# A change to a kernel

A Trainium2 kernel in Tile. Each change is traced through the code before it is run; then its result is given, and at the end why.

## The inputs

From the reference program:

~~~python
D_MODEL = 2048
BATCH = 1
SEQ = 256
DEPTH = 2
CHUNK = 64
EPS = 1e-6
NEG_INF = -1e30
ROPE_THETA = 500000.0
N_HEADS_A = 8
HEAD_DIM = 128
ROT_DIM = HEAD_DIM // 4
N_IDX_HEADS = 8
IDX_DIM = 64
IDX_ROT_DIM = IDX_DIM // 4
TOPK_MAX = 256
Q_BLOCK = 128
WIDTH_A = N_HEADS_A * HEAD_DIM
WIDTH_B = D_MODEL // 4
SSM_GROUP = 16
N_SSM_GROUPS = WIDTH_B // SSM_GROUP
SSM_STATE = 64
WIDTH_C = D_MODEL // 4
POOL_WINDOWS = (2, 4, 8, 16)
POOL_GROUP = WIDTH_C // 4
N_BRANCH = 3
D_FF = 5504
CONV_WIDTH = 3
Q_W = WIDTH_A
K_W = HEAD_DIM
V_W = HEAD_DIM
QI_W = N_IDX_HEADS * IDX_DIM
KI_W = IDX_DIM
WI_W = N_IDX_HEADS
U_W = WIDTH_B
P_W = WIDTH_C
IN_SPLITS = (Q_W, Q_W + K_W, Q_W + K_W + V_W, Q_W + K_W + V_W + QI_W,
             Q_W + K_W + V_W + QI_W + KI_W, Q_W + K_W + V_W + QI_W + KI_W + WI_W,
             Q_W + K_W + V_W + QI_W + KI_W + WI_W + U_W)
D_IN = Q_W + K_W + V_W + QI_W + KI_W + WI_W + U_W + P_W
kernel_name = "chunk_causal_hybrid_dsa_s5_pool_convffn"
~~~

The reference program's inputs, by name, type and shape:

~~~text
x: float32 [1, 256, 2048]
c: float32 [1, 2048]
positions: int32 [1, 256]
w_ada: float32 [2, 2048, 12288]
b_ada: float32 [2, 12288]
g_norm1: float32 [2, 2048]
g_norm2: float32 [2, 2048]
w_in: float32 [2, 2048, 2888]
g_q: float32 [2, 128]
g_k: float32 [2, 128]
a_re: float32 [2, 32, 64]
a_im: float32 [2, 32, 64]
b_re: float32 [2, 32, 64, 16]
b_im: float32 [2, 32, 64, 16]
c_re: float32 [2, 32, 16, 64]
c_im: float32 [2, 32, 16, 64]
d_skip: float32 [2, 512]
log_dt: float32 [2, 32]
w_glu: float32 [2, 512, 512]
w_pool: float32 [2, 4, 128, 128]
pool_scale: float32 [2, 512]
p_a: float32 [2, 1024, 2048]
p_b: float32 [2, 512, 2048]
p_c: float32 [2, 512, 2048]
w_gate: float32 [2, 3, 2048, 2048]
b_gate: float32 [2, 3, 2048]
w_out: float32 [2, 2048, 2048]
w_up: float32 [2, 2048, 11008]
conv_w: float32 [2, 3, 5504]
conv_b: float32 [2, 5504]
w_down: float32 [2, 5504, 2048]
~~~

## The kernel

This version passes the check below. Parts that the changes do not touch are left out, as marked.

~~~python
import math
from contextlib import ExitStack
from types import SimpleNamespace
import numpy as np
import concourse.bass as bass
import concourse.tile as tile
from concourse import mybir
F32 = mybir.dt.float32
F32R = mybir.dt.float32r
I32 = mybir.dt.int32
AF = mybir.ActivationFunctionType
OP = mybir.AluOpType
AX = mybir.AxisListType
PSUM = bass.MemoryType.PSUM
DEPTH = 2
D = 2048
T = 256
KT = D // 128
H = 8
HI = 8
DI = 64
WB = 512
DFF = 5504
FT = DFF // 128
FA = 22
TOPK = 64
EPS = 1e-6
NEG = -1e30
MARK = -3e38
OFF = -2e38
SCALE = 128 ** -0.5
WINDOWS = (2, 4, 8, 16)
KVW = 64 + 8 + 128 + 128
SLOT = 1024
NRAW, NHI, NLO, NADA, APRE = 4, 4, 3, 4, 4
FREE = "free"
_P, _Q = {}, {}
# ... lines 38 to 44 left out
PW = sum(w for _, w in _P.values())
QW = sum(w for _, w in _Q.values())
C_ID, C_ONE, C_FREQ, C_POOL, C_SEL = 0, 128, 256, 272, 336
CW = 337
def _parts(value, bits, n):
    out, rest = [], value
    for _ in range(n - 1):
        e = math.floor(math.log2(abs(rest)))
        q = 2.0 ** (e - bits + 1)
        p = math.floor(rest / q) * q
        out.append(p)
        rest -= p
    return out + [float(np.float32(rest))]
FREQ = (500000.0 ** (-np.arange(16) * (2.0 / 32))).astype(np.float32)
PIO2 = _parts(math.pi / 2, 12, 4)
LN2 = _parts(math.log(2.0), 14, 2)
MAGIC = 1.5 * 2.0 ** 23
FIRST = 48
ADA_PLAN = ((0, 18), (8, 34), (18, 50), (30, 66), (48, 66), (140, 128), (204, 160), (296, 192), (460, 296), (580, 320), (670, 356), (770, 384))
ADA = [(0, [(1, t), (0, t)], 2 if t < 4 else 4, True) for t in (0, 2, 4, 8, 12)]
# ... lines 65 to 70 left out
EARLY = ("oa", "big8", "qiT", "u", "m2k0", "m2k1", "pt0", "pt1")
class Unit:
    def __init__(self, nk, rhs, evac, after=None, full=False):
        self.nk, self.rhs, self.evac, self.full = nk, rhs, evac, full
        self.cnt, self.ps, self.bank = 0, None, None
        self.after, self.before = after, False
        if after:
            after.before = True
class Pools:
    def __init__(self, early, late):
        self.early, self.late = early, late
    def tile(self, shape, dtype, name, tag, bufs=1):
        pool = self.early if tag in EARLY else self.late
        return pool.tile(shape, dtype, name=name, tag=tag, bufs=bufs)
class Kernel:
    def __init__(self, ctx, tc, a):
        self.tc, self.nc, self.a = tc, tc.nc, a
        nc = self.nc
        self.cpool = ctx.enter_context(tc.tile_pool(name="cpool", bufs=1))
        self.spool = ctx.enter_context(tc.tile_pool(name="spool", bufs=1))
        self.hpool = ctx.enter_context(tc.tile_pool(name="hpool", bufs=1))
        self.epool = ctx.enter_context(tc.tile_pool(name="epool", bufs=1))
        self.psum = ctx.enter_context(tc.tile_pool(name="psum", bufs=1, space=PSUM))
        self.slots = []
# ... lines 95 to 100 left out
        self.raw, self.hi, self.lo = {}, {}, {}
        self.slot_no = 0
        self.ada_tiles, self.ada_next, self.ada_on_pe = {}, 0, True
        dpool = ctx.enter_context(tc.tile_pool(name="dpool", bufs=1, space=bass.MemoryType.DRAM))
        self.x_save = dpool.tile([128, KT, T], F32, name="x_save")
        ctx.enter_context(tc.manual_schedule())
    @staticmethod
    def size(ap):
        n = 1
        for s in ap.shape[1:]:
            n *= s
        return n
    def tt(self, out, a, b, op):
        self.credit -= 0.069 + 1.04e-3 * self.size(out)
        self.nc.vector.tensor_tensor(out, a, b, op=op)
    def stt(self, out, a, s, b, op0, op1):
        self.credit -= (0.069 if isinstance(s, float) else 0.13) + 1.04e-3 * self.size(out)
        self.nc.vector.scalar_tensor_tensor(out, a, s, b, op0=op0, op1=op1)
    def ts(self, out, a, s1, s2, op0, op1=None):
        self.credit -= 0.069 + 0.7e-3 * self.size(out)
        if op1 is None:
            self.nc.vector.tensor_scalar(out, a, s1, None, op0=op0)
        else:
            self.nc.vector.tensor_scalar(out, a, s1, s2, op0=op0, op1=op1)
    def vcopy(self, out, a):
        self.credit -= 0.069 + 0.7e-3 * self.size(out)
        self.nc.vector.tensor_copy(out, a)
    def act(self, out, a, func, bias=0.0, scale=1.0, accum_out=None):
        self.acredit -= 0.2 + 0.833e-3 * self.size(out)
        if accum_out is None:
            self.nc.scalar.activation(out, a, func, bias=bias, scale=scale)
        else:
            self.nc.scalar.activation(out, a, func, bias=bias, scale=scale, accum_out=accum_out)
    def mm(self, out, lhsT, rhs, start=True, stop=True):
        self.nc.tensor.matmul(out, lhsT, rhs, start=start, stop=stop)
    def spawn(self, gen, provides=(), low=False):
        (self.low if low else self.tasks).append((gen, provides))
    def spawn_evac(self, gen):
        self.fresh.append(gen)
    def step_evacs(self):
        for g in list(self.evacs):
            try:
                next(g)
            except StopIteration:
                self.evacs.remove(g)
        self.evacs += self.fresh
        self.fresh = []
    def step_task(self, t, force=False):
        while force or (self.credit > 0 and self.acredit > -1.0):
            try:
                if next(t[0]) is None:
                    return
            except StopIteration:
                (self.tasks if t in self.tasks else self.low).remove(t)
                return
    def step(self):
        self.step_evacs()
        for t in list(self.low):
            self.step_task(t, force=self.ada_on_pe)
        for t in list(self.tasks):
            self.step_task(t)
    def require(self, *keys):
        for key in keys:
            n = 0
            while key not in self.done:
                self.step_evacs()
                for t in self.tasks + self.low:
                    if key[0] in t[1] or n > 20:
                        self.step_task(t, force=True)
                n += 1
                assert n < 1000, key
    def finish(self):
        self.slot_no += 10000
        while self.tasks or self.low or self.evacs or self.fresh:
            self.step_evacs()
            for t in self.tasks + self.low:
                self.step_task(t, force=True)
        self.slot_no -= 10000
    def wait_for(self, *keys):
        for key in keys:
            while key not in self.done:
                yield None
    def bank(self):
        i = self.banks.pop(0)
        return i, self.psum.tile([128, 512], F32, name=f"b{i}", tag=f"b{i}")
    def take_bank(self, left=None):
        while len(self.banks) <= (self.left if left is None else left):
            yield None
        return self.bank()
    def free_bank(self, i):
        if i is not None:
            self.banks.append(i)
    def mm_bank(self):
        n = 0
        while not self.banks:
            self.step_evacs()
            n += 1
            if n > 20:
                for t in self.tasks:
                    self.step_task(t, force=True)
            assert n < 1000
        return self.bank()
    def freeing(self, gen, banks):
        for v in gen:
            if v == FREE:
                self.banks += banks
                banks = []
            else:
                yield v
        self.banks += banks
    def fold(self, ps, tile):
        if ps.shape[1] == T:
            return ps
        x = tile()
        self.act(x, ps[:, T:], AF.Copy)
        yield None
        self.tt(x, x, ps[:, :T], OP.add)
        yield FREE
        yield None
        return x
    def add_scaled(self, x, ps, scale):
        for i in range(ps.shape[1] // T):
            self.stt(x, ps[:, i * T:(i + 1) * T], scale, x, OP.mult, OP.add)
    def fold_tile(self, tag, bufs):
        return lambda: self.epool.tile([128, T], F32, name="fo", tag=tag, bufs=bufs)
    def stream(self, slots, pre=None):
        n = len(self.slots)
        for src, emit in slots:
            self.slots.append(SimpleNamespace(src=src, w=src.shape[1], emit=emit, pre=pre))
            pre = None
        return n
    def block_slots(self, src, blocks):
        assert src.shape[0] == -(-len(blocks) // 8)
        parts = [blocks[i:i + 8] for i in range(0, len(blocks), 8)]
        return [(src[p, :, :len(bl) * 128], self.block_emitter(bl)) for p, bl in enumerate(parts)]
    def stream_blocks(self, src, blocks, pre=None):
        return self.stream(self.block_slots(src, blocks), pre)
    def block_emitter(self, bl):
        def emit(hi, lo):
            for j, (u, k) in enumerate(bl):
                self.block(u, k, hi[:, j * 128:(j + 1) * 128], lo[:, j * 128:(j + 1) * 128])
        return emit
    def block(self, u, k, hi, lo):
        x = u.rhs(k)
        first, last = u.cnt == 0, u.cnt == u.nk - 1
        u.cnt += 1
        if first:
            if u.after:
                ps = u.after.bank[1]
            else:
                u.bank = self.mm_bank()
                ps = u.bank[1]
            u.ps = ps if u.full else ps[:, T:] if u.after else ps[:, :T]
        ps = u.ps
        if u.full:
            self.nc.tensor.matmul(ps, hi, x, start=first, stop=False, skip_group_check=True)
            self.nc.tensor.matmul(ps[:, T:], lo, x[:, :T], start=False, stop=last, skip_group_check=True)
            if last:
                self.spawn_evac(self.freeing(u.evac(ps), [u.bank[0]]))
            return
        ops = [(hi, x[:, :T]), (lo, x[:, :T]), (hi, x[:, T:])]
        if not first:
            ops.reverse()
        shared = bool(u.after or u.before)
        for i, (w, r) in enumerate(ops):
            self.nc.tensor.matmul(ps, w, r, start=first and i == 0 and not u.after,
                                  stop=last and i == 2 and not u.before, skip_group_check=shared)
        if last:
            self.spawn_evac(self.freeing(u.evac(ps), [] if u.before else [(u.after or u).bank[0]]))
    def fetch(self, s):
        if s < len(self.slots):
            o = self.slots[s]
            self.raw[s] = self.spool.tile([128, SLOT], F32, name="raw", tag="raw", bufs=NRAW)
            self.nc.sync.dma_start(self.raw[s][:, :o.w], o.src)
    def make_hi(self, s):
        if s < len(self.slots):
            o = self.slots[s]
            self.hi[s] = self.spool.tile([128, SLOT], F32R, name="whi", tag="whi", bufs=NHI)
            self.act(self.hi[s][:, :o.w], self.raw[s][:, :o.w], AF.Copy)
    def make_lo(self, s):
        if s < len(self.slots):
            o = self.slots[s]
            self.lo[s] = self.spool.tile([128, SLOT], F32R, name="wlo", tag="wlo", bufs=NLO)
            self.tt(self.lo[s][:, :o.w], self.raw.pop(s)[:, :o.w], self.hi[s][:, :o.w].bitcast(F32), OP.subtract)
            self.fetch(s + NRAW)
    def run_stream(self):
        n = len(self.slots)
        for s in range(n):
# ... lines 289 to 291 left out
            self.make_lo(s + NLO - 1)
            if o.pre:
                o.pre()
            o.emit(self.hi.pop(s), self.lo.pop(s))
            self.credit = max(min(self.credit + 2.6 * o.w / SLOT, 2.0), -2.0)
# ... lines 297 to 299 left out
    def start_stream(self):
        for s in range(NHI - 1):
            self.make_hi(s)
        for s in range(NLO - 1):
            self.make_lo(s)
    def exp(self, pool, out, x, w):
        tmp = pool.tile([128, 6, w], F32, name="ftmp", tag="prod")
# ... lines 307 to 335 left out
    def sincos(self, pool, sin, cos, x, w):
        tmp = pool.tile([128, 7, w], F32, name="ftmp", tag="prod")
# ... lines 338 to 386 left out
    def ada_fetch(self, upto):
        while self.ada_next < upto:
            i = self.ada_next
            pool, bufs = self.ada_ring if i < 64 and i % (NADA + APRE) < APRE else (self.cpool, NADA)
            t = pool.tile([128, 1024], F32, name="adaw", tag="adaw", bufs=bufs)
            self.nc.sync.dma_start(t, self.a["w_ada"][i])
            self.ada_tiles[i] = t
            self.ada_next += 1
    def ada_group(self, i0, l, chunks, wt, on_pe, ahead, last):
        def mine(i, n):
            self.ada_fetch(min(i + n, last))
            return [self.ada_tiles.pop(i + j) for j in range(n)]
        m = len(chunks)
# ... lines 400 to 415 left out
        else:
            for g in range(m):
                acc = self.cpool.tile([128, 512], F32, name="acc", tag="acc", bufs=1)
# ... lines 419 to 442 left out
        acc = self.cpool.tile([128, 512], F32, name="acc", tag="acc", bufs=1)
# ... lines 444 to 457 left out
    def ada_columns(self, acc, wt):
        b, ps = yield from self.take_bank()
        for j in range(wt):
            self.nc.tensor.transpose(ps[:, j * 128:(j + 1) * 128], acc[:, j * 128:(j + 1) * 128], self.ident)
        yield None
        return b, ps[:, :128 * wt].rearrange("p (j s) -> p j s", j=wt)
    def ada_done(self, l, part, t, x):
        n = x.shape[1]
        ts = slice(16 * part + t, 16 * part + t + n)
        self.tt(self.mod[l][:, ts], x, self.vec(l, "b_ada")[:, ts], OP.add)
        self.done |= {("mod", l, part, t + j) for j in range(n)}
    def ada_task(self, lo, hi, ahead, last):
        i = sum(2 * wt * len(chunks) for _, chunks, wt, _ in ADA[:lo])
        for l, chunks, wt, on_pe in ADA[lo:hi]:
            yield from self.ada_group(i, l, chunks, wt, on_pe, ahead, last)
            i += 2 * wt * len(chunks)
    def ada_early(self, n):
        return n > np.interp(self.slot_no, *zip(*ADA_PLAN))
    def load_lvecs(self, l):
        self.lvecs = self.cpool.tile([128, QW], F32, name="lvecs", tag="lvecs", bufs=1)
        self.nc.scalar.dma_start(self.lvecs, self.a["lvecs"][l])
    def need_mod(self, l, part):
        self.slot_no += 10000
        self.require(*[("mod", l, part, t) for t in range(KT)])
        self.slot_no -= 10000
    def vec(self, l, name):
        if name in _P:
            o, w = _P[name]
            return self.vecs[:, l, o:o + w]
        o, w = _Q[name]
        return self.lvecs[:, o:o + w]
    def sq_acc(self, x, n):
        sq = self.epool.tile([128, T], F32, name="sq", tag="sq", bufs=3)
        self.act(sq, x, AF.Square)
        yield None
        if n == 0:
            self.sqa = self.cpool.tile([128, T], F32, name="sqa", tag="sqa", bufs=1)
            self.vcopy(self.sqa, sq)
        elif n < KT - 1:
            self.tt(self.sqa, self.sqa, sq, OP.add)
        else:
            self.sql = sq
    def rstd_row(self):
        b, ps = self.mm_bank()
        for i, x in enumerate((self.sqa, self.sql)):
            for j in range(2):
                self.nc.tensor.matmul(ps[:, 256 + j:257 + j], x[:, j * 128:(j + 1) * 128], self.ones[:, :1],
                                      start=i + j == 0, stop=i + j == 2, skip_group_check=True)
        v = self.cpool.tile([128, 2], F32, name="rv", tag="rv", bufs=2)
        self.ts(v, ps[:, 256:258], 1.0 / D, EPS, OP.mult, OP.add)
        self.rsqrt(v, v, 2)
        for j in range(2):
            self.mm(ps[:, j * 128:(j + 1) * 128], v[:, j:j + 1].to_broadcast([128, 128]), self.ident)
        return b, ps
    def rsqrt(self, out, v, w):
        self.nc.gpsimd.tensor_tensor(out, v, self.mhalf.to_broadcast([128, w]), op=OP.pow)
    def norm(self, l, which, x):
        b, ps = self.rstd_row()
        rs = self.epool.tile([128, T], F32, name="rs", tag="rs", bufs=1)
        self.act(rs, ps[:, :T], AF.Copy)
        sh, sc = (0, 1) if which == 1 else (3, 4)
        self.hn = SimpleNamespace(
            l=l, x=x, rs=rs, first=(b, ps[:, :T]), sh=sh, sc=sc, n=0, gain=self.vec(l, "g1" if which == 1 else "g2"),
            g=self.cpool.tile([128, KT], F32, name="gsc", tag="gsc", bufs=2),
            h=self.hpool.tile([128, KT, 2 * T], F32R, name="h", tag="h", bufs=1))
    def hrhs(self, k):
        o = self.hn
        while o.n < min(k + 4, KT):
# ... lines 526 to 534 left out
            ts = [self.epool.tile([128, T], F32, name="nt", tag="nt", bufs=3) for _ in ks]
# ... lines 536 to 546 left out
    def wide_slots(self, src, unit):
        npc, _, per, w = src.shape
        return [(src[p].rearrange("p k w -> p (k w)"), self.wide_emitter(unit, p * per, per, w)) for p in range(npc)]
    def wide_emitter(self, unit, k0, n, w):
        per = 4 if unit.acc else KT
        def emit(hi, lo):
            if k0 % per == 0:
                unit.banks, unit.ps = zip(*[self.mm_bank() for _ in range(2)])
            for i in range(n):
                k = k0 + i
                x = self.hrhs(k)
                wh, wl = hi[:, i * w:(i + 1) * w], lo[:, i * w:(i + 1) * w]
                for t in range(2):
                    ps = unit.ps[t][:, :w]
                    xh = x[:, t * 128:(t + 1) * 128]
                    xl = x[:, T + t * 128:T + (t + 1) * 128]
                    self.mm(ps, xh, wh, start=k % per == 0, stop=False)
                    self.mm(ps, xh, wl, start=False, stop=False)
                    self.mm(ps, xl, wh, start=False, stop=k % per == per - 1)
            if (k0 + n) % per == 0:
                if unit.acc:
                    self.spawn_evac(self.partial(unit, k0 // per, unit.ps, unit.banks, w))
                else:
                    self.spawn_evac(unit.evac(unit.ps, unit.banks))
        return emit
    def partial(self, unit, c, ps, banks, w):
        for t in range(2):
            self.add_up(unit.acc[t][:, :w], ps[t][:, :w], c)
            self.free_bank(banks[t])
        if c == 3:
            yield from unit.evac(unit.acc, (None, None))
    def add_up(self, acc, ps, c):
        if c:
            self.tt(acc, acc, ps, OP.add)
        else:
            self.act(acc, ps, AF.Copy)
    def rope(self, x, nh, half, t):
        c, s = (self.cosq, self.sinq) if half == 16 else (self.cosi, self.sini)
        w = 2 * half
        pa = self.mx.tile([128, nh, w], F32, name="ra", tag="ra", bufs=1)
        pb = self.mx.tile([128, nh, w], F32, name="rb", tag="rb", bufs=1)
        def bc(tab, lo, hi):
            return tab[:, t, lo:hi].unsqueeze(1).to_broadcast([128, nh, hi - lo])
        self.tt(pa, x[:, :, 0:w], bc(c, 0, w), OP.mult)
        self.tt(pb[:, :, 0:half], x[:, :, half:w], bc(s, 0, half), OP.mult)
        self.tt(pb[:, :, half:w], x[:, :, 0:half], bc(s, half, w), OP.mult)
        self.tt(x[:, :, 0:w], pa, pb, OP.add)
    def evac_qi(self, ps, banks):
        st = self.st
        st.qiT = self.mx.tile([128, 4, T], F32, name="qiT", tag="qiT")
        xs = []
        for t in range(2):
            x = self.mx.tile([128, 8, DI], F32, name="qi", tag=f"m2k{t}")
# ... lines 600 to 614 left out
    def evac_kv(self, ps, banks):
        st = self.st
        mx = self.mx
        st.kT = mx.tile([128, T], F32, name="kT", tag="kT")
        st.kiT = mx.tile([128, T], F32, name="kiT", tag="kiT")
        st.v = mx.tile([128, 2, 128], F32, name="v", tag="v")
        st.wi = mx.tile([128, 2, HI], F32, name="wi", tag="wi")
        k = mx.tile([128, 2, 128], F32, name="k", tag="k")
        ki = mx.tile([128, 2, 2, DI], F32, name="ki", tag="ki")
        ss = mx.tile([128, 2], F32, name="ssk", tag="ssk")
# ... lines 625 to 649 left out
    def evac_q(self, c):
        def gen(ps, banks):
            st = self.st
            yield from self.wait_for(("q", st.l, 0) if c else ("qi", st.l))
            if c == 0:
                st.qT = self.mx.tile([128, H, T], F32, name="qT", tag="big8")
            ss = self.mx.tile([128, 2, 4], F32, name="ssq", tag="ssq", bufs=2)
            xs = []
            for t in range(2):
                x = self.mx.tile([128, 4, 128], F32, name="q", tag=f"m2k{t}")
# ... lines 660 to 682 left out
    def index_task(self, t):
        st, mx = self.st, self.mx
        l = st.l
        yield from self.wait_for(("qi", l), ("kv", l))
        nk = 128 * (t + 1)
        per = 512 // nk
        sc = mx.tile([128, nk], F32, name="isc", tag=f"isc{t}")
        order = [h for r in range(2) for h in range(r, HI, 2)]
        for g in range(HI // per):
# ... lines 692 to 699 left out
            rl = mx.tile([128, 512], F32, name="rl", tag=f"pt{t}")
# ... lines 701 to 712 left out
        wk = [mx.tile([128, nk], F32, name="wk", tag=f"wk{i}{t}") for i in range(2)]
        m8 = mx.tile([128, 8], F32, name="m8", tag=f"m8{t}")
# ... lines 715 to 724 left out
        st.bias[t] = sc
        self.done.add(("idx", l, t))
    def attention_task(self, part):
        st, mx, l = self.st, self.mx, self.st.l
# ... lines 729 to 731 left out
        if st.oa is None:
            st.oa = mx.tile([128, H, 2 * T], F32R, name="oa", tag="oa")
        for t in range(2):
# ... lines 735 to 737 left out
            for g in range(part, H // per, 2):
# ... lines 739 to 745 left out
                lg = mx.tile([128, per, nk], F32, name="lg", tag=f"m2k{part}")
                mxv = mx.tile([128, 3, per], F32, name="mxv", tag=f"mxv{part}")
# ... lines 748 to 762 left out
                pt = mx.tile([128, t + 1, per, 128], F32, name="pt", tag=f"pt{part}")
# ... lines 764 to 785 left out
    def evac_copy(self, name, j, dst, tag, c=None):
        def gen(ps):
            if getattr(self.st, dst, None) is None:
                setattr(self.st, dst, self.mx.tile([128, 4, T], F32, name=dst, tag=tag))
            x = getattr(self.st, dst)[:, j]
            if ps.shape[1] == T:
                self.add_up(x, ps, c)
            else:
                yield from self.fold(ps, lambda: x)
            if c in (None, 3):
                self.done.add((name, self.st.l, j))
            return
            yield
        return gen
    def move_p(self):
        st = self.st
        yield from self.wait_for(("qk", st.l, 0), ("qk", st.l, 1), *[("pa", st.l, j) for j in range(4)])
        st.p = self.mx.tile([128, 4, T], F32, name="p", tag="qiT")
        for j in range(4):
            self.act(st.p[:, j], st.pa[:, j], AF.Copy)
            self.done.add(("p", st.l, j))
        yield 1
    def s5_prepare(self, l, mx):
        st = self.p5 = SimpleNamespace()
        def t(name, w=16):
            pool = self.cpool if name in ("r", "sn", "cs", "nsn") else mx
            return pool.tile([128, w], F32, name=name, tag="s_" + name, bufs=1)
        cp = [mx.tile([128, 16, 32], F32, name="cp", tag="cp", bufs=2) for _ in range(2)]
# ... lines 814 to 824 left out
        st.r, st.sn, st.cs = r, sn, cs
        st.nsn = t("nsn", 128)
        self.ts(st.nsn, sn, -1.0, None, OP.mult)
        st.e0 = self.cpool.tile([128, 16, 2, 16], F32, name="e0", tag="e0", bufs=1)
        u1 = mx.tile([128, 16, 8], F32, name="e0a", tag="e0a")
# ... lines 830 to 841 left out
        are, aim = self.vec(l, "a_re"), self.vec(l, "a_im")
# ... lines 843 to 860 left out
        st.cc = self.cpool.tile([128, 2, 16, 32], F32, name="cc", tag="cc", bufs=1)
        tmp = mx.tile([128, 16, 32], F32, name="ctmp", tag="e0t")
# ... lines 863 to 873 left out
    def s5_tables(self, pair):
        p5 = self.p5
        tbs = [self.mx.tile([128, 2, T], F32, name="tb", tag="tb", bufs=2) for _ in pair]
        prs = self.mx.tile([128, 2, 2, 128], F32, name="pr", tag="prod", bufs=2)
# ... lines 878 to 890 left out
    def s5_task(self):
        st, mx, l = self.st, self.mx, self.st.l
        yield from self.wait_for(("p5", l))
        p5 = self.p5
        for j in range(4):
            bp = mx.tile([128, 2, 128], F32, name="bp", tag="bp", bufs=2)
            self.nc.gpsimd.dma_start(bp, self.a["b_ssm"][l, :, j])
            yb, yp = yield from self.take_bank()
            for i0 in (0, 2):
# ... lines 900 to 902 left out
                for i in (i0, i0 + 1):
                    b, ps = yield from self.take_bank()
                    bus.append((b, ps.rearrange("p (c t) -> p c t", c=2)))
                for c in range(2):
                    for i, (b, bu) in zip((i0, i0 + 1), bus):
# ... lines 908 to 910 left out
                for i, tb, (b, bu) in zip((i0, i0 + 1), tbs, bus):
                    p = mx.tile([128, 4, T], F32, name="prod", tag="prod", bufs=2)
                    ps.append(p)
                    self.tt(p[:, 0:2], bu, tb[:, 0:2], OP.mult)
                    self.tt(p[:, 2:4], bu, tb[:, ::-1], OP.mult)
# ... lines 916 to 928 left out
                    yield 1
                for n, (ci, qi) in enumerate(((0, 0), (0, 1), (1, 3), (1, 2))):
                    for i, p in zip((i0, i0 + 1), ps):
                        self.mm(yp[32 * i:32 * i + 32, :T], p5.cc[:, ci, 4 * j + i, :], p[:, qi], start=n == 0,
# ... lines 933 to 935 left out
            g, g2 = (self.epool.tile([128, T], F32, name="yt", tag="sq", bufs=3) for _ in range(2))
# ... lines 937 to 947 left out
        st.yh = mx.tile([128, 4, 2 * T], F32R, name="yh", tag="big8")
        yield from self.split([(st.u[:, j], st.yh[:, j, :T], st.yh[:, j, T:], None) for j in range(4)])
        self.done.add(("y", l))
    def split(self, parts):
        for i in range(len(parts) + 1):
            if i < len(parts):
                x, hi, _, _ = parts[i]
                self.act(hi, x, AF.Copy)
            if i > 0:
                x, hi, lo, key = parts[i - 1]
                self.tt(lo, x, hi.bitcast(F32), OP.subtract)
                if key:
                    self.done.add(key)
                yield 1
    def evac_glu(self, n):
        def gen(ps):
            st = self.st
            if n == 0:
                st.ob = self.mx.tile([128, 4, 2 * T], F32R, name="ob", tag="oa")
            t = self.epool.tile([128, T], F32, name="e1", tag=("sq", "nt")[n % 2], bufs=3)
            self.act(t, ps, AF.Tanh, scale=0.25)
            yield None
            self.stt(st.u[:, n], t, 1.0, st.u[:, n], OP.add, OP.mult)
            self.act(st.ob[:, n, :T], st.u[:, n], AF.Copy, scale=0.25)
            yield None
            self.stt(st.ob[:, n, T:], st.u[:, n], 0.25, st.ob[:, n, :T].bitcast(F32), OP.mult, OP.subtract)
            self.done.add(("ob", st.l, n))
        return gen
    def pool_task(self):
        st, mx, l = self.st, self.mx, self.st.l
        wps = []
        for g, win in enumerate(WINDOWS):
            yield from self.wait_for(("p", l, g))
            wps.append(mx.tile([128, 128], F32, name="wp", tag="wp", bufs=4))
# ... lines 982 to 984 left out
            while m < win:
                nx = self.epool.tile([128, T], F32, name="pw", tag="nt", bufs=3)
# ... lines 987 to 997 left out
        st.oc = mx.tile([128, 4, 2 * T], F32R, name="oc", tag="big8")
        pss = []
        for g in range(4):
            if g % 2 == 0:
                b, ps = yield from self.take_bank()
            pss.append((b, ps[:, g % 2 * T:][:, :T]))
            self.mm(pss[g][1], wps[g], st.p[:, g])
        yield None
        sc = self.vec(l, "pool_scale")
        for g, (_, ps) in enumerate(pss):
            self.act(st.oc[:, g, :T], ps, AF.Copy, scale=sc[:, g:g + 1])
        yield None
        for g, (b, ps) in enumerate(pss):
            self.stt(st.oc[:, g, T:], ps, sc[:, g:g + 1], st.oc[:, g, :T].bitcast(F32), OP.mult, OP.subtract)
            if g % 2:
                self.free_bank(b)
        self.done.add(("oc", l))
    def evac_gate(self, br, n):
        def gen(ps):
            st = self.st
            if br == 2:
                t = st.m[:, n]
            elif br == 1 and 8 <= n < 12:
                if n == 8:
                    st.th4 = self.mx.tile([128, 4, T], F32, name="th4", tag="qiT")
                t = st.th[br, n] = st.th4[:, n - 8]
            else:
                t = st.th[br, n] = self.epool.tile([128, T], F32, name="th", tag="th", bufs=8)
            x = yield from self.fold(ps, lambda: t)
            self.act(t, x, AF.Tanh, bias=st.bgh[:, 16 * br + n:16 * br + n + 1], scale=0.5)
            self.done.add(("th", st.l, br, n))
        return gen
    def evac_proj(self, br, n):
        def gen(ps):
            st = self.st
            x = yield from self.fold(ps, self.fold_tile("nt", 3))
            yield from self.wait_for(("th", st.l, br, n))
            if br == 2:
                self.stt(st.m[:, n], st.m[:, n], 1.0, x, OP.add, OP.mult)
            else:
                th = st.th.pop((br, n))
                self.stt(th, th, 1.0, x, OP.add, OP.mult)
                self.tt(st.m[:, n], st.m[:, n], th, OP.add)
            self.done.add(("m", br, st.l, n))
        return gen
    def layer(self, l):
        a = self.a
        st = SimpleNamespace(l=l, th={}, u=None, p=None, oa=None, bias={})
        hrhs = self.hrhs
        def start_mixer():
            if l > 0:
                self.require(*[("x", l - 1, n) for n in range(KT)])
                self.load_lvecs(l)
                self.norm(l, 1, self.x)
            self.left = 0
            self.st = st
        def open_mixer():
# ... lines 1055 to 1060 left out
            self.mx.late = self.mxs.enter_context(self.tc.tile_pool(name=f"mb{l}", bufs=1))
            if l == 0:
                self.spawn(self.move_p(), ("p",))
            st.bgh = self.mx.tile([128, 48], F32, name="bgh", tag="bgh")
            self.ts(st.bgh, self.vec(l, "b_gate"), 0.5, None, OP.mult)
            self.spawn(self.pool_task(), ("oc",))
            for t in range(2):
                self.spawn(self.index_task(t), ("idx", "qk"))
            for part in range(2):
                self.spawn(self.attention_task(part), ("oa", "lg", "oc"))
            self.spawn(self.s5_task(), ("y",))
        u_order = [(j, k) for k in range(KT) for j in range(4)]
        def narrow(c, name, acc):
            units = []
            for j in range(4):
                units.append(Unit(4, hrhs, self.evac_copy(name, j, acc, "u", c), after=units[-1] if j % 2 else None))
            src = a["w_u" if name == "u" else "w_p"][l, 2 * c:2 * c + 2]
            return self.block_slots(src, [(units[j], k) for j, k in u_order[16 * c:16 * c + 16]])
        def start_layer():
            start_mixer()
            part = self.mx.tile([128, 4, 2, 512], F32, name="part", tag="oa")
            for i in range(3):
                wide[i].acc = [part[:, i, t] for t in range(2)]
            wide[3].acc = [self.mx.tile([128, 512], F32, name="part", tag=f"pt{t}") for t in range(2)]
            st.pa = part[:, 3].rearrange("p t (j q) -> p (t j) q", q=T)
        wide = [SimpleNamespace(evac=e, acc=l == 0)
                for e in (self.evac_q(0), self.evac_q(1), self.evac_qi, self.evac_kv)]
        sq0, sq1, si, sk = (self.wide_slots(a[n][l], u) for n, u in zip(("w_q0", "w_q1", "w_qi", "w_kv"), wide))
        if l == 0:
            for c in range(4):
                r = slice(2 * c, 2 * c + 2)
                su = narrow(c, "u", "u")
                n = self.stream([s for i in range(2) for s in (su[i], si[r][i], sk[r][i])]
                                + sq0[r] + sq1[r] + narrow(c, "pa", "pa"), start_layer if c == 0 else None)
            self.slots[n + 1].pre = open_mixer
        else:
            units = []
            for j in range(4):
                units.append(Unit(KT, hrhs, self.evac_copy("u", j, "u", "u"), after=units[-1] if j % 2 else None))
            su = self.block_slots(a["w_u"][l], [(units[j], k) for j, k in u_order])
            for c in range(4):
                r = slice(2 * c, 2 * c + 2)
                self.stream(su[r] + si[r] + sk[r], start_mixer if c == 0 else None)
            self.slots[-5].pre = open_mixer
            self.stream(sq0 + sq1)
        def pool_projection():
            bl = []
            for j in range(4):
                u = Unit(KT, hrhs, self.evac_copy("p", j, "p", "qiT"), full=True)
                bl += [(u, k) for k in range(KT)]
            self.stream_blocks(a["w_p"][l], bl, pre=lambda: self.require(("qk", l, 0), ("qk", l, 1)))
        def src(attr, *keys):
            def rhs(k):
                self.require(*keys)
                return getattr(st, attr)[:, k]
            return rhs
        def gates(br, ns, pre=None):
            bl = []
            for n in ns:
                u = Unit(KT, hrhs, self.evac_gate(br, n), full=True)
                bl += [(u, k) for k in range(KT)]
            i0 = 16 * br + ns[0]
            self.stream_blocks(a["w_gate"][l, 2 * i0:2 * (i0 + len(ns))], bl, pre=pre)
        def proj(br, name, nk, rhs, ns, pre=None):
            bl = []
            for n in ns:
                u = Unit(nk, rhs, self.evac_proj(br, n), full=nk >= 8)
                bl += [(u, k) for k in range(nk)]
            p0 = ns[0] * nk // 8
            self.stream_blocks(a[name][l, p0:p0 + len(ns) * nk // 8], bl, pre=pre)
        def alloc_m():
            st.m = self.hpool.tile([128, KT, T], F32, name="m", tag="xm", bufs=1)
        every = list(range(KT))
        gates(2, every[:8], pre=alloc_m)
        if l > 0:
            pool_projection()
        gates(2, every[8:])
        oa = src("oa", ("oa", l, 0), ("oa", l, 1))
        if l == 0:
            gates(0, every[:8])
        proj(2, "p_c", 4, src("oc", ("oc", l)), every)
        if l == 0:
            proj(0, "p_a", 8, oa, every[:8])
        for g in range(0 if l else 4, 8):
            ns = every[2 * g:2 * g + 2]
            gates(0, ns)
            proj(0, "p_a", 8, oa, ns)
        def yrhs(k):
            self.require(("y", l))
            return st.yh[:, k]
        def obrhs(k):
            self.require(("ob", l, k))
            return st.ob[:, k]
        units = [Unit(4, yrhs, self.evac_glu(n)) for n in range(4)]
        gates(1, every[:10])
        self.stream_blocks(a["w_glu"][l], [(u, k) for u in units for k in range(4)])
        gates(1, every[10:12])
        proj(1, "p_b", 4, obrhs, every[:4])
        gates(1, every[12:])
        proj(1, "p_b", 4, obrhs, every[4:], pre=lambda: self.spawn(self.split_task(st), ("mh", "split")))
        def load_x():
            self.require(("split", l))
            self.x = self.hpool.tile([128, KT, T], F32, name="x", tag="xm", bufs=1)
            srcx = a["xT"] if l == 0 else self.x_save
            for g in range(4):
                self.nc.gpsimd.dma_start(self.x[:, 4 * g:4 * g + 4], srcx[:, 4 * g:4 * g + 4])
            self.need_mod(l, 2)
            gt = self.cpool.tile([128, KT], F32, name="gth", tag="gth", bufs=1)
            self.ts(gt, self.mod[l][:, 32:48], 0.5, None, OP.mult)
            st.gth = gt
        def mrhs(k):
            self.require(("mh", l, k))
            return st.mh[:, k]
        units = [Unit(KT, mrhs, self.evac_out(st, n), full=True) for n in range(KT)]
        order = self.out_order()
        bl = [(units[n], k) for n, k in order]
        n = self.stream_blocks(a["w_out"][l], bl)
        self.slots[n + 1].pre = load_x
        def open_ffn():
            self.require(*[("x1", l, n) for n in range(KT)])
            self.mxs.close()
            self.fx = ExitStack()
            self.fp = self.fx.enter_context(self.tc.tile_pool(name=f"fp{l}", bufs=1))
            self.norm(l, 2, self.x)
            st.hid = {}
        def hidrhs(k):
            self.require(("hid", l, k))
            return st.hid[k]
        ups = []
        for i in range(FT):
            p = SimpleNamespace(i=i)
            ua = Unit(KT, hrhs, self.evac_a(st, p), full=True)
            ub = Unit(KT, hrhs, self.evac_b(st, p), full=True)
            ups.append((ua, ub))
        def up(lo, hi, pre=None):
            bl = [(ups[i][e], k) for i, e, k in self.up_order(lo, hi)]
            return self.stream_blocks(a["w_up"][l, 4 * lo:4 * hi], bl, pre=pre)
        def down(lo, hi, name, final):
            units = [Unit(hi - lo, hidrhs, self.evac_down(st, n, final), full=True) for n in range(KT)]
            self.stream_blocks(a[name][l], [(units[n], k) for n, k in self.down_order(lo, hi)],
                               pre=lambda: self.need_mod(l, 5))
        def prepare():
            if l + 1 < DEPTH:
                self.spawn(self.s5_prepare(l + 1, self.fp), ("p5",))
        up(0, FA + 1, pre=open_ffn)
        n = len(self.slots)
        down(0, FA, "w_down_a", False)
        self.slots[n + 1].pre = prepare
        up(FA + 1, FT)
        down(FA, FT, "w_down_b", True)
    @staticmethod
    def out_order():
        o = [(n, k) for ks in (range(12), range(12, KT)) for n in range(4) for k in ks]
        return o + [(n, k) for n in range(4, KT) for k in range(KT)]
    @staticmethod
    def up_order(lo, hi):
        o = [(i, e, k) for k in range(KT) for i in (lo, lo + 1) for e in range(2)] if lo == 0 else []
        return o + [(i, e, k) for i in range(lo + (2 if o else 0), hi) for k in range(KT) for e in range(2)]
    @staticmethod
    def down_order(lo, hi):
        late = hi - 2
        o = [(n, k) for n in (0, 1) for k in range(lo, late)]
        o += [(n, k) for n in (0, 1) for k in range(late, hi)]
        return o + [(n, k) for n in range(2, KT) for k in range(lo, hi)]
    def split_task(self, st):
        l = st.l
        st.mh = self.hpool.tile([128, KT, 2 * T], F32R, name="mh", tag="h", bufs=1)
        for n in range(0, KT, 4):
            yield from self.wait_for(*[("m", 1, l, n + i) for i in range(4)])
            yield from self.split([(st.m[:, k], st.mh[:, k, :T], st.mh[:, k, T:], ("mh", l, k))
                                   for k in range(n, n + 4)])
        self.done.add(("split", l))
    def evac_out(self, st, n):
        def gen(ps):
            self.add_scaled(self.x[:, n], ps, st.gth[:, n:n + 1])
            yield FREE
            yield from self.sq_acc(self.x[:, n], n)
            self.done.add(("x1", st.l, n))
        return gen
    def evac_a(self, st, p):
        def gen(ps):
            l, i = st.l, p.i
            cw = self.vec(l, "conv_w")
            x = self.fp.tile([128, T], F32, name="fa", tag="fa", bufs=2)
            p.t = self.fp.tile([128, T], F32, name="ft", tag="ft", bufs=3)
            p.th = self.fp.tile([128, T], F32, name="fth", tag="fth", bufs=3)
            yield from self.fold(ps, lambda: x)
            self.act(p.t, x, AF.Identity, scale=cw[:, 3 * i + 2:3 * i + 3], bias=self.vec(l, "conv_b")[:, i:i + 1])
            yield None
            self.stt(p.t[:, 1:], x[:, :T - 1], cw[:, 3 * i + 1:3 * i + 2], p.t[:, 1:], OP.mult, OP.add)
            self.stt(p.t[:, 2:], x[:, :T - 2], cw[:, 3 * i:3 * i + 1], p.t[:, 2:], OP.mult, OP.add)
            self.act(p.th, p.t, AF.Tanh, scale=0.5)
            p.stage = True
        return gen
    def evac_b(self, st, p):
        def gen(ps):
            l, i = st.l, p.i
            x = yield from self.fold(ps, self.fold_tile("th", 8))
            while not getattr(p, "stage", False):
                yield None
            yield None
            hid = self.fp.tile([128, 2 * T], F32R, name="hid", tag="hid", bufs=23)
            self.stt(p.th, p.th, 1.0, p.t, OP.add, OP.mult)
            self.tt(p.t, p.th, x, OP.mult)
            self.act(hid[:, :T], p.t, AF.Copy, scale=0.5)
            yield None
# ... lines 1267 to 1270 left out
    def evac_down(self, st, n, final):
        def gen(ps):
            l = st.l
            self.add_scaled(self.x[:, n], ps, self.mod[l][:, 80 + n:81 + n])
            yield FREE
            if final:
                dst = self.a["out"] if l == DEPTH - 1 else self.x_save
                self.nc.gpsimd.dma_start(dst[:, n], self.x[:, n])
                if l < DEPTH - 1:
                    yield from self.sq_acc(self.x[:, n], n)
                self.done.add(("x", l, n))
        return gen
    def run(self):
        nc, a = self.nc, self.a
        self.const = self.cpool.tile([128, CW], F32, name="const")
        self.vecs = self.cpool.tile([128, DEPTH, PW], F32, name="vecs")
        cin = self.cpool.tile([128, KT], F32, name="cin")
        posi = self.cpool.tile([128, 2], I32, name="posi")
# ... lines 1289 to 1295 left out
        self.mhalf = self.cpool.tile([128, 1], F32, name="mhalf")
        nc.vector.memset(self.mhalf, -0.5)
        self.mod = [self.cpool.tile([128, 96], F32, name=f"mod{l}") for l in range(DEPTH)]
        self.cact = self.cpool.tile([128, KT], F32, name="cact")
# ... lines 1300 to 1304 left out
        self.x = self.hpool.tile([128, KT, T], F32, name="x", tag="xm", bufs=1)
# ... lines 1306 to 1309 left out
        pre = self.fx.enter_context(self.tc.tile_pool(name="pre", bufs=1))
# ... lines 1311 to 1327 left out
    def open_early(self, l):
        self.mxs = ExitStack()
        self.mx = Pools(self.mxs.enter_context(self.tc.tile_pool(name=f"ma{l}", bufs=1)), None)
    def first_ada(self):
        yield from self.ada_task(0, 2, APRE + NADA, 16)
        yield from self.ada_task(2, 5, APRE + NADA, 64)
        while ("open", 0) not in self.done:
            yield None
        self.ada_fetch(64 + NADA)
        for _ in range(6):
            yield None
        yield from self.ada_task(5, len(ADA), NADA, DEPTH * 192)
    def rope_tables(self, pre, posi):
        c = self.cpool
        posf = pre.tile([128, 2], F32, name="posf")
        self.vcopy(posf, posi)
        ang, sn, cs = (pre.tile([128, 2, 16], F32, name=n) for n in ("ang", "sn", "cs"))
# ... lines 1345 to 1349 left out
        self.cosq, self.sinq = (c.tile([128, 2, 32], F32, name=n) for n in ("cosq", "sinq"))
        self.cosi, self.sini = (c.tile([128, 2, 16], F32, name=n) for n in ("cosi", "sini"))
# ... lines 1352 to 1356 left out
def _layout(w, order):
    k, n = w.shape
    b = w.reshape(k // 128, 128, n // 128, 128).transpose(0, 2, 1, 3)
    ks = np.array([o[0] for o in order])
    ns = np.array([o[1] for o in order])
    x = b[ks, ns]
    npc = -(-len(order) // 8)
    if npc * 8 != len(order):
        x = np.concatenate([x, np.zeros((npc * 8 - len(order), 128, 128), w.dtype)])
    return np.ascontiguousarray(x.reshape(npc, 8, 128, 128).transpose(0, 2, 1, 3).reshape(npc, 128, 1024))
def _nmajor(w):
    k, n = w.shape
    return _layout(w, [(i, j) for j in range(n // 128) for i in range(k // 128)])
def _wide(w, per):
    n = w.shape[1]
    npc = -(-KT // per)
    x = w.reshape(KT, 128, n)
    if npc * per != KT:
        x = np.concatenate([x, np.zeros((npc * per - KT, 128, n), w.dtype)])
    return np.ascontiguousarray(x.reshape(npc, per, 128, n).transpose(0, 2, 1, 3))
def _ada(w, chunks, wt, by_k):
    w = w.reshape(KT, 128, 6, 2048)
    x = np.stack([w[:, :, part, 128 * t:128 * (t + wt)] for part, t in chunks])
    x = x.transpose(1, 0, 2, 3) if by_k else x
    return x.reshape(-1, 8 // wt, 128, 128 * wt).transpose(0, 2, 1, 3).reshape(-1, 128, 1024)
def _cols(v):
    return v.reshape(-1, 128).T
# ... lines 1384 to 1400 left out
        vecs.append(np.concatenate([v[n] for n in _P], axis=1))
        lvecs.append(np.concatenate([v[n] for n in _Q], axis=1))
# ... lines 1403 to 1426 left out
    def per_layer(fn, x):
        return np.stack([fn(x[l]) for l in range(DEPTH)])
# ... lines 1429 to 1441 left out
    for n, lo, hi in (("w_down_a", 0, FA), ("w_down_b", FA, FT)):
        o[n] = per_layer(lambda x: _layout(x, [(k, n) for n, k in Kernel.down_order(lo, hi)]), i["w_down"])
    return {k: np.ascontiguousarray(v) for k, v in o.items()}
def program(arrays):
    import concourse.bacc as bacc
    nc = bacc.Bacc("TRN2", target_bir_lowering=False, num_devices=1)
    a = {n: nc.dram_tensor("in_" + n, v.shape, mybir.dt.from_np(v.dtype), kind="ExternalInput").ap()
         for n, v in arrays.items()}
    a["out"] = nc.dram_tensor("out", (128, KT, T), F32, kind="ExternalOutput").ap()
    with tile.TileContext(nc) as tc, ExitStack() as ctx:
        Kernel(ctx, tc, a).run()
    return nc
def kernel(**inputs):
    from concourse.bass_utils import run_bass_kernel_spmd
    arrays = _arrays(inputs)
    nc = program(arrays)
    r = run_bass_kernel_spmd(nc, [{"in_" + n: v for n, v in arrays.items()}], core_ids=[0])
    y = r.results[0]["out"]
    return np.ascontiguousarray(y.transpose(1, 0, 2).reshape(D, T).T)[None]
~~~

## The check

Each version is built for the chip and then run in the instruction-level simulator with its race detector on. The run must end, and the outputs must be finite and agree with the reference within bounds. A version can fail by a data race, a semaphore race, a deadlock, NaN or inf, wrong values, a read of memory that it has not written, or a refusal by the build. The simulator fills memory that was never written with NaN and refuses most reads of bytes that still belong to an earlier tile. Tile gives a tile its slot at its first write; tiles of one tag take their slots in the order in which the code first writes them, while other ready work may be reordered; a deadlock over slots is found when the kernel is built.

## Change 1, to the kernel above

~~~diff
--- before.py
+++ after.py
@@ -238,7 +238,24 @@
     def block_emitter(self, bl):
         def emit(hi, lo):
             for j, (u, k) in enumerate(bl):
-                self.block(u, k, hi[:, j * 128:(j + 1) * 128], lo[:, j * 128:(j + 1) * 128])
+                if not u.full:
+                    self.block(u, k, hi[:, j * 128:(j + 1) * 128], lo[:, j * 128:(j + 1) * 128])
+            later = []
+            for j, (u, k) in enumerate(bl):
+                if u.full:
+                    x = u.rhs(k)
+                    if u.cnt == 0:
+                        u.bank = self.mm_bank()
+                        u.ps = u.bank[1]
+                    self.nc.tensor.matmul(u.ps, hi[:, j * 128:(j + 1) * 128], x, start=u.cnt == 0, stop=False,
+                                          skip_group_check=True)
+                    u.cnt += 1
+                    later.append((u, j, x, u.cnt == u.nk))
+            for u, j, x, last in later:
+                self.nc.tensor.matmul(u.ps[:, T:], lo[:, j * 128:(j + 1) * 128], x[:, :T], start=False, stop=last,
+                                      skip_group_check=True)
+                if last:
+                    self.spawn_evac(self.freeing(u.evac(u.ps), [u.bank[0]]))
         return emit
     def block(self, u, k, hi, lo):
         x = u.rhs(k)
@@ -250,14 +267,8 @@
             else:
                 u.bank = self.mm_bank()
                 ps = u.bank[1]
-            u.ps = ps if u.full else ps[:, T:] if u.after else ps[:, :T]
+            u.ps = ps[:, T:] if u.after else ps[:, :T]
         ps = u.ps
-        if u.full:
-            self.nc.tensor.matmul(ps, hi, x, start=first, stop=False, skip_group_check=True)
-            self.nc.tensor.matmul(ps[:, T:], lo, x[:, :T], start=False, stop=last, skip_group_check=True)
-            if last:
-                self.spawn_evac(self.freeing(u.evac(ps), [u.bank[0]]))
-            return
         ops = [(hi, x[:, :T]), (lo, x[:, :T]), (hi, x[:, T:])]
         if not first:
             ops.reverse()
@@ -1021,6 +1032,10 @@
                 if n == 8:
                     st.th4 = self.mx.tile([128, 4, T], F32, name="th4", tag="qiT")
                 t = st.th[br, n] = st.th4[:, n - 8]
+            elif br == 1 and 12 <= n < 14:
+                if n == 12:
+                    st.th2 = self.mx.tile([128, 2, T], F32, name="th2", tag="m2k0")
+                t = st.th[br, n] = st.th2[:, n - 12]
             else:
                 t = st.th[br, n] = self.epool.tile([128, T], F32, name="th", tag="th", bufs=8)
             x = yield from self.fold(ps, lambda: t)
@@ -1152,12 +1167,14 @@
             self.require(("ob", l, k))
             return st.ob[:, k]
         units = [Unit(4, yrhs, self.evac_glu(n)) for n in range(4)]
-        gates(1, every[:10])
+        gates(1, every[:12])
         self.stream_blocks(a["w_glu"][l], [(u, k) for u in units for k in range(4)])
-        gates(1, every[10:12])
+        gates(1, every[12:14])
         proj(1, "p_b", 4, obrhs, every[:4])
-        gates(1, every[12:])
-        proj(1, "p_b", 4, obrhs, every[4:], pre=lambda: self.spawn(self.split_task(st), ("mh", "split")))
+        gates(1, every[14:15])
+        proj(1, "p_b", 4, obrhs, every[4:8], pre=lambda: self.spawn(self.split_task(st), ("mh", "split")))
+        gates(1, every[15:])
+        proj(1, "p_b", 4, obrhs, every[8:])
         def load_x():
             self.require(("split", l))
             self.x = self.hpool.tile([128, KT, T], F32, name="x", tag="xm", bufs=1)
~~~

### Trace

1. Hunks in diff order.
   a. `block_emitter`: full units now emit all `hi` matmuls of a slot, then all `lo` matmuls. It touches banks `b0`..`b7`, `u.cnt`, `u.bank`, and the `evac` spawn.
   b. `block`: the full branch is removed; `u.ps` is now half of a bank.
   c. `evac_gate`: gates (1,12) and (1,13) write `th2`, [128,2,256] F32, tag `m2k0`.
   d. `layer`: branch-1 order is now gates 0-11, glu, gates 12-13, p_b 0-3, gate 14, p_b 4-7 (spawns `split_task`), gate 15, p_b 8-15.

2. Hunk a, PSUM bits. A `gates` unit (nk=16) covers two slots. Slot 1, j=0: `start=u.cnt == 0` is true, `stop=False`, over all 512 columns; j=1..7 have start False. Then eight `lo` matmuls go to `ps[:, T:]` with start False. The Trainium skill (PSUM page) states that `first_mm` clears the bank's bits and that later matmuls add where the bit is set; the first `hi` set every column, so the `lo` products add. In slot 2 the last `later` entry carries `last` True and is the final matmul into the bank. The arithmetic is the same sum in a different order.

3. Hunk a, crossing units. For `down` with nk=22, n=0 and n=1 take 40 blocks, then 2+2, so slot 5 ends those two units and starts n=2 with 4 blocks. Does `mm_bank` for n=2 starve, since the evacs of 0 and 1 are spawned only afterwards? Three banks are open where eight exist, and older evacs are stepped by `mm_bank` itself. `up_order(0, ...)` already opens four. No starvation follows from the printed lines.

4. Hunk a, requirements. Can `u.rhs(k)` require something that an evac of the same slot provides? Each slot with full units comes from one `stream_blocks` call. Full units read `h`, `oa`, `mh` or `hid`; none of these is produced by the unit reading it. `hid` comes from the preceding `up` slots, whose evacs are already spawned. This closes.

5. Hunk b. Non-full units pass through `if not u.full` to `block`, so `ps[:, T:] if u.after else ps[:, :T]` covers all that remain. The lines removed contain no other wait.

6. Hunk c. `th2` is 2*256*4 = 2048 bytes. `m2k0` holds `qi` (8*64*4 = 2048) and `q` (4*128*4 = 2048), so there is no growth. `m2k0` is in `EARLY`, hence the early pool. Its last earlier user is `lg` in `attention_task(0)`, traced before `("oa", l, 0)` can satisfy the `p_a` slots. Parts of `attention_task` are left out, but the branch-0 projection precedes this point. The evac of 12 is spawned before that of 13, so `st.th2` exists for 13. Both halves are written by `fold` before Tanh and before `evac_proj`.

7. Hunk d, ring `th` of 8. Gates 0-7 hold all eight; 8-11 go to `th4`, 12-13 to `th2`. p_b 0-3 read and release four tiles before gate 14 is folded, and gate 15 needs one more. The ring suffices.

8. Hunk d, weight indices. `gates(1, every[14:15])`: i0=30, slots 60:62, 16 blocks, 2 slots. p_b `every[4:8]`: p0=2, rows 2:4, 16 blocks. `every[8:]`: p0=4, rows 4:8, 32 blocks, 4 slots. The asserts hold.

9. Hunk d, `split_task`. It is spawned by the `pre` of p_b 4-7. It allocates
   `st.mh = self.hpool.tile([128, KT, 2 * T], F32R, name="mh", tag="h", bufs=1)`.
   The norm's `h` has the same pool, the same tag `h`, and `bufs=1`. So `mh` can get its slot only after every reader of `h` is finished. Is `h` still read after the spawn? Yes: `gates(1, every[15:])` uses `hrhs`, and its 16 blocks read `h` in 32 matmuls over two slots that come after p_b 4-7. Before the change, `gates(1, every[12:])` was wholly emitted before the spawning `pre`.

10. Can `split_task` write `mh` before gate 15 is emitted? Let gate 15 be slots G and G+1, and p_b 4-7 be G-2 and G-1. The only gate is `wait_for(("m", 1, l, n + i))` for n=0, i=0..3. Those keys come from `evac_proj(1, 0..3)`, spawned before gate 14's two slots, G-4 and G-3, so they are normally in `done` by G-2. `step_task` then needs `self.credit > 0 and self.acredit > -1.0`. Each slot adds 2.6 and `make_lo` takes about 1.13; gate 14's fold takes only about 0.34, so vector credit tends upward just before the spawn. The low ada task can take some, but it is paced by `ADA_PLAN`. The exact stepping lines of `run_stream` and part of `ada_group` are left out.

11. The first step of `split` issues ScalarE `act` into `mh[:, 0, :T]`, then `act` for k=1, then VectorE `tt` for k=0. At G-2, `make_lo(G)` is already issued, but `make_lo(G+1)` comes at slot G-1, behind that `tt`. The cycle is: `act` into `mh` waits for the slot of `h`; that slot waits for the matmuls of G+1 reading `h`; those need `lo[G+1]`; that `tt` sits on VectorE behind the `tt` that waits on `mh`. The Trainium skill gives ScalarE and VectorE as strict FIFO, and `tc.manual_schedule()` indicates code order is kept.

12. If the first step falls later, at the end of G-1, weights for G+1 are already made on both engines, so the engine-queue cycle is not forced by those lines. Yet the first write of `mh` still precedes the remaining reads of `h` in code order while one slot exists. An in-order slot allocation cannot satisfy that either. Starting the split after gate 15 is entirely emitted, or hoisting other work past the blocked write, avoids it. Two layers offer the situation twice.

13. Could a wrong read result instead? The old `h` is not released while its readers are pending, so its bytes are not handed over; the outcome is a circular wait, not stale data.

14. Weighing. The reordered matmuls, `th2`, the ring and the weight rows all close. The one fault is `split_task` writing `mh` in the single `h` slot while gate 15 still has to read `h`. The forecast is a slot deadlock found at the build; the remaining doubt lies in the unseen stepping lines and in how far the builder reorders ready work.

Verdict before the run: it deadlocks (chance of passing: 8 in 100).

### Result

The version deadlocked.

~~~text
DeadlockException: Deadlock detected!
Tile x_6956 (needed by I-6957, InstDMACopy from kernel.py::1183) is waiting for a slot of tag 'xm' of pool 'hpool' (bufs=1); all of that tag's slots are held by m_2202.
Tile mh_6643 (needed by I-6644, InstActivation from kernel.py::131) is waiting for a slot of tag 'h' of pool 'hpool' (bufs=1); all of that tag's slots are held by h_181.
Tile raw_6656 (needed by I-6657, InstDMACopy from kernel.py::285) is waiting for a slot of tag 'raw' (without tag= or offset=, a tile's tag is its name) of pool 'spool' (bufs=4); all of that tag's slots are held by raw_6518, raw_6555, raw_6591, raw_6613.
If the tiles on a line above must be live at the same time, raise bufs= for their tag or give some of them another tag.
  line 1474, in kernel: nc = program(arrays)
  line 1468, in program: with tile.TileContext(nc) as tc, ExitStack() as ctx:
~~~

## Trying a fix

Step 9 found it: `mh_6643` waits for the one slot of tag `h`, held by `h_181`; the `x_6956` and `raw_6656` lines are its consequences. The spawn has to follow the last emission that reads `h`, gate 15, so it belongs to the `every[8:]` projection's `pre`.

~~~diff
--- before.py
+++ after.py
@@ -1173,7 +1173,7 @@
         proj(1, "p_b", 4, obrhs, every[:4])
         gates(1, every[14:15])
-        proj(1, "p_b", 4, obrhs, every[4:8], pre=lambda: self.spawn(self.split_task(st), ("mh", "split")))
+        proj(1, "p_b", 4, obrhs, every[4:8])
         gates(1, every[15:])
-        proj(1, "p_b", 4, obrhs, every[8:])
+        proj(1, "p_b", 4, obrhs, every[8:], pre=lambda: self.spawn(self.split_task(st), ("mh", "split")))
         def load_x():
             self.require(("split", l))
~~~

The `pre` runs after both slots of gate 15 are emitted, so every read of `h` and its weights precede the first write of `mh`. `mrhs` and `load_x` can still force the split, since all sixteen projections are emitted before `w_out`. No tile grows. The remaining risk is a fault hidden by the deadlock, in the reordered matmuls, `th2` or the eight `th` buffers; their printed orders and counts close, so passing is likely. Chance of passing: 88 in 100.

The patched version passed the check.

The run confirms that emitting gate 15 before the spawn removes the deadlock; the patched version was not run on a chip. It cures the fault and keeps every reordered hunk, giving up only the chance to split during p_b 4-7 and gate 15. "The spawn has to follow" is too strong: step 11's cycle needs gate 15's weights unfinished, so a split that starts once they are made need not deadlock.

## Why change 1 failed

The rule comes from the code (`bufs=1`) and the message: with each engine's work kept in traced order, neither a tile's first write nor work that waits for it may stand on a queue ahead of work that the last readers of its slot's previous tile need. Before the change, `gates(1, every[12:])` stood ahead of the spawning `pre`, so every read of `h` was emitted first.

On a chip. The build stops while the instructions are being ordered, so no program exists and nothing reaches a chip.

The trace in hindsight. The forecast was right. Step 9 decided it, and step 11 gave the likely cycle through weight preparation; the held `raw` slots fit it, though the message does not name the closing pair of instructions.

Step 12 goes too far. It says that an in-order slot allocation cannot satisfy a first write of `mh` that comes before the remaining reads of `h`, even when gate 15's weights are already made. The check lets other ready work be reordered, and the message shows the build reaching I-6957 and I-6657 on other queues while I-6644 was blocked. With those weights made, and nothing else that gate 15's matmuls need queued behind the blocked write or its waiters, they could run on TensorE and release `h`, so code order alone does not force a deadlock.

Step 10's timing rested on the unprinted stepping lines of `run_stream`; the message does not show at which weight slot `split` first stepped. Steps 2 to 8 examined the reordered matmuls, `th2`, the ring and the weight rows; the patched version keeps all of them and passes, which settles those doubts for the check, though no run tested a hunk alone.

To carry over. When a change moves the spawn of a task that first writes a tile in a `bufs=1` tag, or moves other work past that spawn, list every later-emitted read of the tile now holding that slot, and check whether what those reads need stands on an engine's queue behind the new write or behind work that waits for it.
